# A change to a kernel

A Trainium2 kernel in raw Bass. Each change is traced through the code before it is run; then its result is given, and at the end why.

## The inputs

From the reference program:

~~~python
D_MODEL = 1024
BATCH = 1
SEQ = 256
DEPTH = 2
GRID_W = 64
CTX_LEN = 256
N_MIXERS = 2
Q_BLOCK = 128
NORM_EPS = 1e-6
ROPE_THETA = 10000.0
N_MOD = 6
MLA_HEADS = 8
MLA_Q_RANK = 384
MLA_KV_RANK = 256
MLA_NOPE_DIM = 128
MLA_ROPE_DIM = 64
MLA_V_DIM = 128
GQA_HEADS = 8
GQA_KV_HEADS = 2
GQA_GROUP = GQA_HEADS // GQA_KV_HEADS
GQA_HEAD_DIM = 128
PEER_HEADS = 8
PEER_N_KEYS = 128
PEER_N_EXPERTS = PEER_N_KEYS * PEER_N_KEYS
PEER_KEY_DIM = 256
PEER_HALF_DIM = PEER_KEY_DIM // 2
PEER_TOPK = 16
PEER_CHUNK = 128
kernel_name = 'hybrid_mla_gqa_peer_dit'
_drawn_inputs = setup_inputs
def setup_inputs(seed: int = 0) -> dict:
    key = jax.random.key(seed)
    ks = jax.random.split(key, 64)
    counter = [0]
    def nrm(shape, scale):
        k = ks[counter[0]]
        counter[0] += 1
        return jax.random.normal(k, shape, jnp.float32) * scale
    def gain(n):
        return 1.0 + nrm((n,), 0.02)
    d = D_MODEL
    inp = {
        'x': nrm((BATCH, SEQ, d), 1.0),
        'c': nrm((BATCH, d), 1.0),
        'ctx': nrm((BATCH, CTX_LEN, d), 1.0),
        'c_ctx': nrm((d,), 1.0),
    }
    for i in range(DEPTH):
        pre = 'l%d_' % i
        inp[pre + 'ada_w'] = nrm((d, N_MOD * d), 0.5 * d ** -0.5)
        inp[pre + 'ada_b'] = nrm((N_MOD * d,), 0.01)
        inp[pre + 'norm_mix'] = gain(d)
        inp[pre + 'norm_ffn'] = gain(d)
        if i % N_MIXERS == 0:
            inp[pre + 'mla_w_in'] = nrm((d, MLA_Q_RANK + MLA_KV_RANK + MLA_ROPE_DIM), d ** -0.5)
            inp[pre + 'mla_q_norm'] = gain(MLA_Q_RANK)
            inp[pre + 'mla_w_uq'] = nrm((MLA_Q_RANK, MLA_HEADS * (MLA_NOPE_DIM + MLA_ROPE_DIM)), MLA_Q_RANK ** -0.5)
            inp[pre + 'mla_kv_norm'] = gain(MLA_KV_RANK)
            inp[pre + 'mla_w_ukv'] = nrm((MLA_KV_RANK, MLA_HEADS * (MLA_NOPE_DIM + MLA_V_DIM)), MLA_KV_RANK ** -0.5)
            inp[pre + 'mla_w_o'] = nrm((MLA_HEADS * MLA_V_DIM, d), (MLA_HEADS * MLA_V_DIM) ** -0.5)
        else:
            inp[pre + 'gqa_w_qkv'] = nrm((d, (GQA_HEADS + 2 * GQA_KV_HEADS) * GQA_HEAD_DIM), d ** -0.5)
            inp[pre + 'gqa_q_norm'] = gain(GQA_HEAD_DIM)
            inp[pre + 'gqa_k_norm'] = gain(GQA_HEAD_DIM)
            inp[pre + 'gqa_w_o'] = nrm((GQA_HEADS * GQA_HEAD_DIM, d), (GQA_HEADS * GQA_HEAD_DIM) ** -0.5)
        inp[pre + 'peer_w_query'] = nrm((d, PEER_HEADS * PEER_KEY_DIM), d ** -0.5)
        inp[pre + 'peer_k1'] = nrm((PEER_HEADS, PEER_N_KEYS, PEER_HALF_DIM), PEER_HALF_DIM ** -0.5)
        inp[pre + 'peer_k2'] = nrm((PEER_HEADS, PEER_N_KEYS, PEER_HALF_DIM), PEER_HALF_DIM ** -0.5)
        inp[pre + 'peer_u'] = nrm((PEER_N_EXPERTS, d), d ** -0.5)
        inp[pre + 'peer_v'] = nrm((PEER_N_EXPERTS, d), 1.0)
    inp['norm_out'] = gain(d)
    return inp
def setup_inputs(seed=0):
    import zlib
    import numpy as np
    out = dict(_drawn_inputs(seed))
    spreads = {}
    factors = {'l0_norm_mix': 4.983,
     'l0_mla_q_norm': 7.521,
     'l0_mla_kv_norm': 4.278,
     'l1_ada_b': 2.704,
     'l1_norm_mix': 8.0,
     'l1_gqa_q_norm': 8.0,
     'l1_gqa_k_norm': 8.0,
     'norm_out': 7.697,
     'l1_norm_ffn': 6.757}
    for name, (base, spread) in spreads.items():
        noise = np.random.default_rng([zlib.crc32(name.encode()), seed]).standard_normal(out[name].shape)
        drawn = base * np.exp(spread * noise) if base else spread * noise
        out[name] = __import__('jax').numpy.asarray(drawn.astype(out[name].dtype))
    for name, factor in factors.items():
        out[name] = (out[name] * factor).astype(out[name].dtype)
    return out
~~~

## The kernel

This version passes the check below. Parts that the changes do not touch are left out, as marked.

~~~python
import math
from contextlib import ExitStack
import numpy as np
import concourse.bass as bass
from concourse import mybir
F32, BF16, U32, I32 = mybir.dt.float32, mybir.dt.bfloat16, mybir.dt.uint32, mybir.dt.int32
ALU = mybir.AluOpType
ACT = mybir.ActivationFunctionType
AX = mybir.AxisListType
P = 128
D = 1024
KD = D // P
CTX, SEQ = 256, 256
TOK = CTX + SEQ
NC = TOK // P
CC = CTX // P
EPS = 1e-6
H = 8
NOPE, ROPE = 128, 64
QR, KVR = 384, 256
KQ, KKV = QR // P, KVR // P
HALF = 384
GKV = 2
NKEY = 128
TOPK = 16
MODW = 6 * D
LAYERS = 2
SH_A, SC_A, G_A, SH_F, SC_F, G_F = range(6)
LAT, CON = 0, 1
NEG = -3.0e38
GRP = 4
NG = TOPK // GRP
RING = TOPK
Q = 32
NQ = P // Q
ADA = NQ * 512
ADA_ROUNDS = MODW // ADA
# ... lines 38 to 46 left out
class Kernel:
    def __init__(self, nc, dram, out):
        self.nc, self.dram, self.out = nc, dram, out
        self.names = 0
    def sem(self, name):
        self.names += 1
        handle = self.nc.alloc_semaphore(name=f"{name}_{self.names}")
        self.phase_sems.append(handle)
        return handle
    def lasting_sem(self, name):
        self.names += 1
        return self.ctx.enter_context(self.nc.semaphore(f"{name}_{self.names}"))
    def view(self, region, at, *shape, dtype=None):
        n = int(np.prod(shape))
        v = region[:, at:at + n]
        if dtype is not None:
            v = v.bitcast(dtype)
        if len(shape) == 2:
            v = v.rearrange("p (a b) -> p a b", a=shape[0])
        if len(shape) == 3:
            v = v.rearrange("p (a b c) -> p a b c", a=shape[0], b=shape[1])
        return v
    def build(self):
        nc = self.nc
        with ExitStack() as ctx:
            self.ctx = ctx
            sb = lambda n, s, d=F32: ctx.enter_context(nc.sbuf_tensor(n, s, d))
            self.ident = sb("ident", [P, P])
            self.x = sb("x", [P, NC, D])
            self.h = sb("h", [P, NC * D])
            self.hT = self.view(sb("hT", [P, KD * TOK]), 0, KD, TOK)
            self.arena = sb("arena", [P, RING * 2 * D])
            self.aux = sb("aux", [P, 7296])
            self.small = sb("small", [P, 384 + P])
            self.bank = [ctx.enter_context(nc.psum_tensor(f"bank{i}", [P, 512], F32)) for i in range(8)]
            self.loaded_x = self.lasting_sem("loaded_x")
            self.adaln()
# ... lines 84 to 173 stand in the diff
        bc_loaded, sq_done, mean_done, sqrt_done, h_step, h_ready, nt_done, nt_copied = (
# ... lines 175 to 181 stand in the diff
                        at = layer * MODW + seg * D
                        sp.dma_start(bc[:, 2 * kd + j, :], self.modd[kd:kd + 1, at:at + D].broadcast_to([P, D])).then_inc(bc_loaded, 16)
            def statistics(act):
                for i, c in enumerate(order):
                    if i:
                        act.wait_ge(sq_done, i)
                    nc.scalar.activation(junk, self.x[:, c, :], ACT.Square, accum_out=ssq[:, i:i + 1]).then_inc(sq_done, 1)
                    if i == 0:
                        act.wait_ge(mean_done, 1)
                        nc.scalar.activation(std[:, 0:1], var[:, 0:1], ACT.Sqrt).then_inc(sqrt_done, 1)
                act.wait_ge(mean_done, 2)
                nc.scalar.activation(std[:, 1:], var[:, 1:], ACT.Sqrt).then_inc(sqrt_done, 1)
            def copies(act, i):
                c = order[i]
                for q in range(2):
                    act.wait_ge(nt_done, 2 * i + q + 1)
                    nc.scalar.copy(self.hT[:, 4 * q:4 * q + 4, c * P:(c + 1) * P], banks[q][:].rearrange("p (a b) -> p a b", a=4)).then_inc(nt_copied, 1)
            def rows(dve):
                steps = 0
                for i, c in enumerate(order):
                    if i < 2:
                        n = slice(0, 1) if i == 0 else slice(1, NC)
                        dve.wait_ge(sq_done, 1 if i == 0 else NC)
                        nc.vector.tensor_scalar(var[:, n], ssq[:, n], 1.0 / D, EPS, ALU.mult, ALU.add).then_inc(mean_done, 1)
# ... lines 206 to 208 left out
                        dve.wait_ge(h_step, steps)
                        dve.wait_ge(bc_loaded, 64)
                    hc = self.h[:, c * D:(c + 1) * D]
                    nc.vector.scalar_tensor_tensor(out=hc, in0=self.x[:, c, :], scalar=rstd[:, i:i + 1], in1=bc[:, 2 * kind(c), :],
                                                   op0=ALU.mult, op1=ALU.mult).then_inc(h_step, 1)
                    steps += 1
                    dve.wait_ge(h_step, steps)
                    nc.vector.tensor_tensor(hc, hc, bc[:, 2 * kind(c) + 1, :], ALU.add).then_inc(h_ready, 1)
            def transposes(pe, i):
                c = order[i]
                pe.wait_ge(h_ready, i + 1)
                if i:
                    pe.wait_ge(nt_copied, 2 * i)
                for q in range(2):
                    for k in range(4):
                        kk = 4 * q + k
                        last = nc.tensor.transpose(banks[q][:, k * P:(k + 1) * P], self.h[:, c * D + kk * P:c * D + (kk + 1) * P], self.ident[:])
                    last.then_inc(nt_done, 1)
        return Steps
# ... lines 228 to 234 stand in the diff
        self.rope_cols = v(self.arena, 7168, TOK)
        self.gcol = v(self.small, 80, 5)
        self.w_o = v(self.arena, 12 * 2 * D, H, D)
# ... lines 238 to 246 stand in the diff
        sp.dma_start(self.rope_cols, d["rope_cols"]).then_inc(self.w_up_loaded, 16)
# ... lines 248 to 254 stand in the diff
        kr = v(self.aux, 1536, 2, 2 * ROPE)
        junk = v(self.aux, 1792, 640)
        ssq, var, std, rstd = (v(self.small, 96 + 8 * i, NC, 2) for i in range(4))
        a_done, sq_done, mean_done, sqrt_done, rstd_done = (sem(n) for n in ("a_done", "sq_done", "mean_done", "sqrt_done", "rstd_done"))
        an_ready_a = sem("an_scaled")
        norm = self.norm_steps(0, list(range(NC)), v(self.arena, 0, 4, D), v(self.arena, 4 * D, D))
        an_ready, kr_step, bank_free, t_done, t_copied = (sem(n) for n in ("an_ready", "kr_step", "bank_free", "t_done", "t_copied"))
        with nc.Block() as block:
            @block.sync
            def _(sp):
                norm.load(sp)
                self.mla_weights(sp)
            @block.tensor
            def _(pe):
                pe.wait_ge(self.loaded_x, 32)
                def project(c):
                    norm.transposes(pe, c)
                    if c == 0:
                        pe.wait_ge(self.w_in_loaded, 48)
                    pe.wait_ge(norm.copied, 2 * c + 2)
                    for half in range(2):
                        if c >= 2:
                            pe.wait_ge(bank_free, c - 1)
                        for k in range(KD):
                            last = nc.tensor.matmul(self.bank[2 * (c % 2) + half][:, 0:HALF], hT[:, k, c * P:(c + 1) * P],
                                                    self.w_in[:, k, half * HALF:(half + 1) * HALF], start=(k == 0), stop=(k == KD - 1))
                        last.then_inc(a_done, 1)
                def transposes(c):
# ... lines 283 to 285 left out
                    for j in range(6):
                        last = nc.tensor.transpose(self.bank[4 + j // 3][:, (j % 3) * P:(j % 3 + 1) * P], an[:, c % 2, j * P:(j + 1) * P], self.ident[:])
                        if j % 3 == 2:
                            last.then_inc(t_done, 1)
# ... lines 290 to 316 left out
            def _(dve):
                norm.rows(dve)
                step = 0
                for c in range(NC):
# ... lines 321 to 328 left out
                    dst = an[:, c % 2, QR + KVR:QR + KVR + ROPE]
# ... lines 330 to 342 left out
                    for j in range(6):
                        dve.wait_ge(t_done, 2 * c + j // 3 + 1)
                        src, dst = self.bank[4 + j // 3][:, (j % 3) * P:(j % 3 + 1) * P], cT[:, j, c * P:(c + 1) * P]
# ... lines 346 to 349 left out
    def attention(self, layer, chunks, keys_of, v_rows, score_terms, scale, head_proj=None, pre=None, between=None):
        nc, v, sem = self.nc, self.view, self.sem
# ... lines 352 to 358 left out
        nch = len(chunks)
        units = [(hd, c) for hd in range(H) for c in chunks]
        U = len(units)
        S_BANK, T_BANK, O_BANK = (3, 4), (5, 6), 7
        lo, hi = chunks[0] * P, (chunks[-1] + 1) * P
        with nc.Block() as block:
# ... lines 365 to 372 left out
            def _(pe):
# ... lines 374 to 387 left out
                def transposes(u):
# ... lines 389 to 392 left out
                    for t in range(keys_of(c) // P):
                        last = nc.tensor.transpose(self.bank[T_BANK[u % 2]][:, t * P:(t + 1) * P], probs[:, u % 2, t * P:(t + 1) * P], self.ident[:])
                    last.then_inc(pt_done, 1)
                def values(u):
# ... lines 397 to 401 left out
                    for t in range(n):
                        last = nc.tensor.matmul(self.bank[O_BANK][:, c * P:(c + 1) * P], v_rows(hd, t), pT[:, u % 2, t * P:(t + 1) * P],
# ... lines 404 to 419 left out
            def _(act):
                if pre:
                    pre("act", act)
                def exps(u):
# ... lines 424 to 427 left out
                    nc.scalar.activation(probs[:, u % 2, 0:keys_of(c)], self.bank[S_BANK[u % 2]][:, 0:keys_of(c)], ACT.Exp,
                                         bias=nbias[:, u:u + 1], scale=scale, accum_out=rsum[:, u:u + 1]).then_inc(exp_done, 1)
# ... lines 430 to 445 left out
            def _(dve):
                if pre:
                    pre("dve", dve)
                def maxima(u):
                    c = units[u][1]
                    dve.wait_ge(s_done, u + 1)
                    nc.vector.tensor_reduce(nmax[:, u:u + 1], self.bank[S_BANK[u % 2]][:, 0:keys_of(c)], AX.X, ALU.max, negate=True).then_inc(mx, 1)
                    dve.wait_ge(mx, u + 1)
                    nc.vector.tensor_scalar(nbias[:, u:u + 1], nmax[:, u:u + 1], scale, None, ALU.mult).then_inc(mx_done, 1)
                def normalise(u):
# ... lines 456 to 460 left out
                    nc.vector.tensor_scalar(pr, pr, rinv[:, u:u + 1], None, ALU.mult).then_inc(p_ready, 1)
                def copy_out(hd):
                    dve.wait_ge(pv_done, nch * (hd + 1))
                    nc.vector.tensor_copy(OT[:, hd, lo:hi], self.bank[O_BANK][:, lo:hi]).then_inc(o_copied, 1)
                if head_proj:
                    head_proj("dve", dve, 0, proj_done, s_done)
                for u in range(U + 1):
# ... lines 468 to 473 left out
                    if u > nch and (u - 1) % nch == 0:
                        copy_out((u - 1) // nch - 1)
                    if between:
                        between("dve", dve, u)
                if nch > 1:
                    copy_out(H - 1)
    @phase
    def mla_attention(self):
        nc, v = self.nc, self.view
        cT = self.cT
        V = v(self.arena, 0, NC, D)
        qn, qr, kn = (v(self.arena, 4096 + 1024 * i, 2, TOK) for i in range(3))
# ... lines 486 to 496 stand in the diff
            if who == "pe":
                eng.wait_ge(self.w_up_loaded, 64)
                for c in range(NC):
                    for n in range(2):
                        for k in range(KKV):
                            last = nc.tensor.matmul(self.bank[2 * c + n][:], cT[:, KQ + k, c * P:(c + 1) * P], self.w_uv[:, k, n * 512:(n + 1) * 512],
                                                    start=(k == 0), stop=(k == KKV - 1))
                        last.then_inc(v_done, 1)
                eng.wait_ge(v_copied, 8)
            if who == "act":
                for i in range(0, 8, 2):
                    eng.wait_ge(v_done, i + 1)
                    nc.scalar.copy(V[:, i // 2, 0:512], self.bank[i][:]).then_inc(v_copied, 1)
            if who == "dve":
                for i in range(1, 8, 2):
                    eng.wait_ge(v_done, i + 1)
# ... lines 513 to 540 stand in the diff
                eng.wait_ge(rot_copied, hd + 1)
                return
            if who == "pe":
                done, = sems
                for j in range(3):
                    if j == 0 and hd:
                        eng.wait_ge(qk_copied, 2 * hd)
                    if j == 1 and hd:
                        eng.wait_ge(rot_copied, hd)
                    if j == 2:
                        eng.wait_ge(qk_copied, 2 * hd + 1)
                    src, w, tiles = [(0, self.w_uq[:, :, hd * 256:hd * 256 + 128], KQ), (0, self.w_uq[:, :, hd * 256 + 128:hd * 256 + 256], KQ),
                                     (KQ, self.w_uk[:, :, hd * P:(hd + 1) * P], KKV)][j]
                    for k in range(tiles):
                        last = nc.tensor.matmul(self.bank[j % 2][:], w[:, k, :], cT[:, src + k, :], start=(k == 0), stop=(k == tiles - 1))
                    last.then_inc(done, 1)
                return
            done, s_done = sems
            if hd >= 2:
                eng.wait_ge(s_done, NC * (hd - 1))
            if who == "act":
                for j, dst in ((0, qn), (2, kn)):
                    eng.wait_ge(done, 3 * hd + j + 1)
                    nc.scalar.copy(dst[:, hd % 2, :], self.bank[j % 2][:]).then_inc(qk_copied, 1)
            else:
                eng.wait_ge(done, 3 * hd + 2)
                nc.vector.tensor_tensor(qr[:, hd % 2, :], self.bank[1][:], self.rope_cols, ALU.mult).then_inc(rot_copied, 1)
# ... lines 568 to 572 left out
    def first_queries(self, layer, sp):
# ... lines 574 to 577 left out
        self.first = [(self.wq, self.keys), (v(self.aux, 3712, KD, P), v(self.small, 384, NKEY))]
# ... lines 579 to 581 left out
        self.first_loaded = self.lasting_sem("first_loaded")
# ... lines 583 to 586 left out
    def peer(self, layer, chunks):
        nc, v, sem = self.nc, self.view, self.sem
        nch = len(chunks)
# ... lines 590 to 614 left out
        before = 2 * GRP * 2 * D
# ... lines 616 to 618 left out
        junk = v(self.arena, before + 7 * D, D)
        ssq, var, std, rstd = (v(sm, 360 + 4 * i, NC) for i in range(4))
        kinds = sorted({kind(c) for c in chunks}, reverse=True)
        rows_loaded, y_done, gated, sq_done, mean_done, sqrt_done, h_ready, t_done, t_copied = (
            sem(n) for n in ("rows_loaded", "y_done", "gated", "sq_done", "mean_done", "sqrt_done", "h_ready", "t_done", "t_copied"))
        added, first_q_done, first_q_copied, first_sc_done, first_sc_copied = (
            sem(n) for n in ("added", "first_q_done", "first_q_copied", "first_sc_done", "first_sc_copied"))
        gathered = [sem(f"gathered{k}") for k in range(RING)]
        slots_free, token, idx_ready, dots_done, gelu_done, w_ready, diag_ready, acc_free = (
            sem(n) for n in ("slots_free", "token", "idx_ready", "dots_done", "gelu_done", "w_ready", "diag_ready", "acc_free"))
        chain, top_ready, exp_done, iota_done, gate_loaded = (sem(n) for n in ("chain", "top_ready", "exp_done", "iota_done", "gate_loaded"))
# ... lines 630 to 635 stand in the diff
        qT_slots = 4 // first_jobs
        place = [divmod(i, nch) for i in range(body + 2)]
        def job_of(i, it):
            hd, c = place[i]
            return it * 4 + (2 * hd + c + first_jobs) if c < 2 else None
        def in_turn(norm, rest):
            norm(0)
            rest(0)
            norm(1)
            if nch > 2:
                norm(2)
# ... lines 647 to 650 left out
        with nc.Block() as block:
            @block.sync
            def _(sp):
                for kd in kinds:
                    for dst, seg in ((gate_a[:, kd, :], G_A), (bc[:, 2 * kd, :], SC_F), (bc[:, 2 * kd + 1, :], SH_F)):
                        at = layer * MODW + seg * D
                        sp.dma_start(dst, self.modd[kd:kd + 1, at:at + D].broadcast_to([P, D])).then_inc(rows_loaded, 16)
                for kd in kinds:
                    seg = layer * MODW + G_F * D
                    sp.dma_start(gate_f[:, kd, :], self.modd[kd:kd + 1, seg:seg + D].broadcast_to([P, D])).then_inc(gate_loaded, 16)
                def load(j):
                    sp.wait_ge(q_done, j)
                    sp.dma_start(wq, self.w_query_rows(layer, j)).then_inc(wq_loaded, 16)
                    sp.wait_ge(sc_done, j)
                    sp.dma_start(keys, self.key_rows(layer, j)).then_inc(keys_loaded, 16)
                sp.sem_inc(wq_loaded, 16 * first_jobs)
                sp.sem_inc(keys_loaded, 16 * first_jobs)
                with sp.Fori(0, H // 2) as it:
                    for i in range(body):
# ... lines 670 to 675 stand in the diff
                with pool.Fori(0, H // 2) as it:
                    for i in range(body):
                        pool.wait_ge(idx_ready, it * body + i + 1)
                        pool.sem_inc(token, 1)
                        for g in range(NG):
                            pool.wait_ge(slots_free, it * (body * NG) + i * NG + g + 1)
                            pool.sem_inc(token, 1)
                            for k in range(g * GRP, (g + 1) * GRP):
                                nc.gpsimd.indirect_dma_start(
                                    out=ring[:, k, :], out_offset=None, in_=table,
                                    in_offset=bass.IndirectOffsetOnAxis(ap=idx[:, i % 2, k:k + 1], axis=0)).then_inc(gathered[k], 16)
            @block.tensor
            def _(pe):
                pe.sem_inc(slots_free, 2)
                def project(i, n):
# ... lines 691 to 693 left out
                    for hd in range(H):
                        last = nc.tensor.matmul(self.bank[2 * (i % 2) + n][:], self.hT[:, hd, c * P:(c + 1) * P], self.w_o[:, hd, n * 512:(n + 1) * 512],
                                                start=(hd == 0), stop=(hd == H - 1))
                    last.then_inc(y_done, 1)
                def front(i):
                    c = chunks[i]
                    pe.wait_ge(h_ready, i + 1)
                    if i == nch - 1:
                        pe.sem_inc(slots_free, NG - 2)
                    if i:
                        pe.wait_ge(t_copied, 2 * i)
                    for q in range(2):
                        for k in range(4):
                            kk = 4 * q + k
                            last = nc.tensor.transpose(self.bank[6 + q][:, k * P:(k + 1) * P], self.h[:, c * D + kk * P:c * D + (kk + 1) * P], self.ident[:])
                        last.then_inc(t_done, 1)
# ... lines 710 to 714 left out
                    for j, (weights, sub) in enumerate(self.first):
                        for k in range(KD):
                            last = nc.tensor.matmul(Q_BANK[:, j * P:(j + 1) * P], weights[:, k, :], self.hT[:, k, c * P:(c + 1) * P],
# ... lines 718 to 722 left out
                    for j, (weights, sub) in enumerate(self.first):
                        at = (first_jobs * (i % qT_slots) + j) * P
                        last = nc.tensor.matmul(S_BANK[:, j * NKEY:(j + 1) * NKEY], qT[:, at:at + P], sub, start=True, stop=True)
                    last.then_inc(first_sc_done, 1)
                def query(j):
                    pe.wait_ge(wq_loaded, j * 16 + 16)
                    for k in range(KD):
                        last = nc.tensor.matmul(Q_BANK[:, lo:hi], wq[:, k, :], self.hT[:, k, lo:hi], start=(k == 0), stop=(k == KD - 1))
                    last.then_inc(q_done, 1)
                def score(j):
                    pe.wait_ge(keys_loaded, j * 16 + 16)
                    pe.wait_ge(q_copied, j + 1)
                    for i, c in enumerate(chunks):
                        last = nc.tensor.matmul(S_BANK[:, i * NKEY:(i + 1) * NKEY], qT[:, c * P:(c + 1) * P], keys, start=True, stop=True)
# ... lines 737 to 751 left out
                with pe.Fori(0, H // 2) as it:
                    for i in range(body):
                        j = job_of(i, it)
                        pe.wait_ge(acc_free, it * body + i + 1)
                        for g in range(NG):
                            pe.wait_ge(diag_ready, it * (body * NG) + i * NG + g + 1)
                            for k in range(GRP):
                                kk = g * GRP + k
                                for n in range(2):
                                    last = nc.tensor.matmul(acc[i % 2][n][:], diag[:, (g % 2) * GRP + k, :], ring[:, kk, D + n * 512:D + (n + 1) * 512],
# ... lines 762 to 820 left out
            def _(dve):
# ... lines 822 to 897 left out
                dve.sem_inc(sc_copied, first_jobs)
                dve.wait_ge(h_ready, nch)
                restart()
                dve.wait_ge(gate_loaded, 16 * len(kinds))
                dve.sem_inc(acc_free, 2)
                with dve.Fori(0, H // 2) as it:
                    for i in range(body):
# ... lines 905 to 908 left out
                        for g in range(NG):
                            for k in range(g * GRP, (g + 1) * GRP):
                                dve.wait_ge(gathered[k], unit * 16 + 16)
                                last = nc.vector.tensor_tensor_reduce(
                                    out=ring[:, k, 0:D], in0=ring[:, k, 0:D], in1=self.h[:, chunks[c] * D:(chunks[c] + 1) * D], scale=1.0, scalar=0.0,
                                    op0=ALU.mult, op1=ALU.add, accum_out=a[:, u, k:k + 1])
                            last.then_inc(dots_done, 1)
                            ks = slice(g * GRP, (g + 1) * GRP)
                            dve.wait_ge(gelu_done, unit * NG + g + 1)
                            nc.vector.tensor_tensor(w[:, u, ks], w[:, u, ks], gate[:, u, ks], ALU.mult).then_inc(w_ready, 1)
# ... lines 919 to 923 left out
                        dve.wait_ge(slots_free, unit * NG + 2 * NG)
                        for n in range(2):
                            s = acc[u][n][:]
                            link(nc.vector.tensor_tensor(s, s, gate_f[:, kind(chunks[c]), n * 512:(n + 1) * 512], ALU.mult))
                        for n in range(2):
                            xs = self.x[:, chunks[c], n * 512:(n + 1) * 512]
                            link(nc.vector.tensor_tensor(xs, xs, acc[u][n][:], ALU.add))
                        dve.sem_inc(acc_free, 1)
                        restart()
    def w_query_rows(self, layer, j):
        return self.dram["w_query"][layer, bass.ds(j, 1), :, :].rearrange("a p (k n) -> p (a k) n", k=KD)
    def key_rows(self, layer, j):
# ... lines 936 to 957 stand in the diff
        kT = self.gkT = v(self.arena, 5120, GKV, TOK)
        n1 = v(self.arena, 6144, NQK, P)
        n2 = v(self.arena, 7424, NQK, P)
        n3 = v(self.arena, 8704, NQK, P)
        junk = v(self.aux, 0, NQK, P)
# ... lines 963 to 969 stand in the diff
        def src(i, j):
            b = self.bank[3 * (i % 2) + (2 if j >= H else j // 4)]
            return b[:, (j % 4 if j < H else j - H) * P:((j % 4 if j < H else j - H) + 1) * P]
        sq_before = [sum(len(heads(x)) for x in range(c)) for c in range(NC + 1)]
        t_before = [sum(3 if order[x] >= CC else 1 for x in range(c)) for c in range(NC + 1)]
        with nc.Block() as block:
# ... lines 976 to 982 stand in the diff
                    c = order[i]
                    if i >= 2:
# ... lines 985 to 997 stand in the diff
                    pe.wait_ge(r_ready, i + 1)
                    groups = ([list(range(0, 4)), list(range(4, 8))] if order[i] >= CC else []) + [[8, 9]]
                    for m, g in enumerate(groups):
                        n = t_before[i] + m
                        if n >= 2:
                            pe.wait_ge(t_copied, n - 1)
                        for jj, j in enumerate(g):
                            last = nc.tensor.transpose(self.bank[6 + n % 2][:, jj * P:(jj + 1) * P], n3[:, j, :], self.ident[:])
                        last.then_inc(t_done, 1)
                for i in range(NC):
# ... lines 1008 to 1012 left out
            def _(act):
                norm.statistics(act)
                norm.copies(act, 0)
                for i, c in enumerate(order):
# ... lines 1017 to 1023 left out
                    nc.scalar.copy(V[:, c, :], self.bank[3 * (i % 2) + 2][:, GKV * P:2 * GKV * P]).then_inc(v_copied, 1)
# ... lines 1025 to 1075 left out
    def layer(self, i):
# ... lines 1077 to 1087 left out
    def finish(self):
        nc, v, sem = self.nc, self.view, self.sem
# ... lines 1090 to 1092 left out
        g_loaded, sq_done, mean_done, sqrt_done, rstd_done, o_ready, stored = (
            sem(n) for n in ("g_loaded", "sq_done", "mean_done", "sqrt_done", "rstd_done", "o_ready", "stored"))
        with nc.Block() as block:
# ... lines 1096 to 1111 left out
            def _(dve):
# ... lines 1113 to 1118 left out
                for i in range(2):
                    nc.vector.scalar_tensor_tensor(out=self.h[:, i * D:(i + 1) * D], in0=self.x[:, CC + i, :], scalar=rstd[:, i:i + 1], in1=gain,
                                                   op0=ALU.mult, op1=ALU.mult).then_inc(o_ready, 1)
def rope_tables(rot):
    rows = SEQ // 64
# ... lines 1124 to 1132 left out
def kernel(**inputs):
# ... lines 1134 to 1136 left out
    def tiles(w):
        return w.reshape(w.shape[0] // P, P, -1).transpose(1, 0, 2)
# ... lines 1139 to 1145 left out
    w_in = g["l0_mla_w_in"]
# ... lines 1147 to 1149 left out
    arrays = {
        "c_cols": np.stack([g["c"][0], g["c_ctx"]]).reshape(2, KD, P).transpose(2, 1, 0),
        "tokens": np.concatenate([g["ctx"][0], g["x"][0]]).reshape(NC, P, D).transpose(1, 0, 2),
        "ident": np.eye(P, dtype=np.float32),
        "ada": np.stack([g[f"l{i}_ada_w"].reshape(KD, P, ADA_ROUNDS, ADA).transpose(2, 0, 1, 3).reshape(-1, P, ADA) for i in range(LAYERS)]),
        "ada_b": np.stack([g[f"l{i}_ada_b"] for i in range(LAYERS)]),
        "gains": np.stack([np.concatenate([g[f"l{i}_norm_ffn"], g[f"l{i}_norm_mix"]]).reshape(NQ, 512) for i in range(LAYERS)]),
        "w_in": tiles(np.concatenate([w_in, swap(w_in[:, QR + KVR:], ROPE // 4)], axis=1)),
        "rope_rows": np.concatenate([cos, sin], axis=1).reshape(NC, P, 2 * ROPE).transpose(1, 0, 2),
        "rope_cols": np.concatenate([cos, sin], axis=1).T,
        "gcol": np.concatenate([g["l0_mla_q_norm"].reshape(KQ, P), g["l0_mla_kv_norm"].reshape(KKV, P)]).T,
        "w_uq": tiles(np.concatenate([uq, swap(uqr, ROPE // 4)], axis=2).reshape(QR, H * 256)),
        "w_uk": tiles(ukv[:, :, :P].reshape(KVR, H * P)),
# ... lines 1163 to 1169 stand in the diff
        "w_query": np.stack([ahead(g[f"l{i}_peer_w_query"].reshape(KD, P, 2 * H, P).transpose(2, 1, 0, 3).reshape(2 * H, P, KD * P)) for i in range(LAYERS)]),
        "norm_out": g["norm_out"][None],
    }
    for i in range(LAYERS):
        arrays[f"uv{i}"] = np.concatenate([g[f"l{i}_peer_u"], g[f"l{i}_peer_v"]], axis=1)
    arrays = {k: np.ascontiguousarray(a) for k, a in arrays.items()}
    nc = bacc.Bacc("TRN2", target_bir_lowering=False, num_devices=1)
    dram = {k: nc.dram_tensor(f"in_{k}", a.shape, mybir.dt.from_np(a.dtype), kind="ExternalInput").ap() for k, a in arrays.items()}
    dram["uv"] = [dram[f"uv{i}"] for i in range(LAYERS)]
    out = nc.dram_tensor("out", (1, SEQ, D), F32, kind="ExternalOutput").ap()
# ... lines 1180 to 1182 left out
~~~

## The check

Each version is built for the chip and then run in the instruction-level simulator with its race detector on. The run must end, and the outputs must be finite and agree with the reference within bounds. A version can fail by a data race, a semaphore race, a deadlock, NaN or inf, wrong values, a read of memory that it has not written, or a refusal by the build. The simulator fills memory that was never written with NaN and refuses most reads of bytes that still belong to an earlier tile. The race detector takes semaphore waits and drains, with what follows from them, as order. Queue order serves between TensorE's matmuls and transposes, except in the row-tile case below; on another engine it does not order a compute instruction's write after an earlier compute instruction's read, whatever the distance. It also counts as data races, when nothing orders them, two engines on one PSUM bank and 32-partition quadrant, reads included; two matmuls from different row tiles of one tiling mode into one bank and quadrant; and two Pool instructions in which different Q7 cores both read or both write the same 16 partitions, the cores being counted from each operand's start partition. A wait on an engine's compute instruction covers its earlier compute instructions. Most reads of SBUF or PSUM bytes last written under another tensor's name are refused, padding included.

## Change 1, to the kernel above

~~~diff
--- before.py
+++ after.py
@@ -84,90 +84,81 @@
             self.layer(0)
             self.layer(1)
             self.finish()
-    def ada_places(self, layer, rows_at, gains_at):
-        self.rows = self.view(rows_at[0], rows_at[1], ADA_ROUNDS, 512)
-        self.gains = gains_at[0][:, gains_at[1]:gains_at[1] + 512]
-        self.ada_rows_loaded = self.sem("ada_rows_loaded")
-        self.ada_sum, self.ada_added, self.ada_done = self.sem("ada_sum"), self.sem("ada_added"), self.sem("ada_done")
-        self.mod_stored[layer] = self.lasting_sem("mod_stored")
-    def ada_load_rows(self, layer, eng):
-        bias = self.dram["ada_b"][layer:layer + 1, :].rearrange("o (i s n) -> s o i n", s=NQ, n=512)
+    def ada_columns(self, vector, i):
+        return vector[:, i * ADA:(i + 1) * ADA].rearrange("k (s n) -> s k n", s=NQ)
+    def ada_load_rows(self, layer, i, rows, eng, loaded):
+        bias = self.ada_columns(self.dram["ada_b"][layer:layer + 1, :], i)
         for s in range(NQ):
-            eng.dma_start(self.rows[s * Q:(s + 1) * Q], bias[s].broadcast_to([Q, ADA_ROUNDS, 512])).then_inc(self.ada_rows_loaded, 16)
-            eng.dma_start(self.gains[s * Q:(s + 1) * Q], self.dram["gains"][layer, s:s + 1, :].broadcast_to([Q, 512])).then_inc(self.ada_rows_loaded, 16)
-    def ada_store(self, layer, eng):
-        eng.wait_ge(self.ada_done, 5)
-        dst = self.modd[:, layer * MODW:(layer + 1) * MODW].rearrange("k (i s n) -> s k i n", s=NQ, n=512)
+            eng.dma_start(rows[s * Q:(s + 1) * Q], bias[s].broadcast_to([Q, 512])).then_inc(loaded, 16)
+    def ada_load_gains(self, layer, gains, eng, loaded):
         for s in range(NQ):
-            eng.dma_start(dst[s], self.rows[s * Q:s * Q + 2]).then_inc(self.mod_stored[layer], 16)
+            eng.dma_start(gains[s * Q:(s + 1) * Q], self.dram["gains"][layer, s:s + 1, :].broadcast_to([Q, 512])).then_inc(loaded, 16)
+    def ada_store(self, layer, i, rows, eng, stored):
+        dst = self.ada_columns(self.modd[:, layer * MODW:(layer + 1) * MODW], i)
+        for s in range(NQ):
+            eng.dma_start(dst[s], rows[s * Q:s * Q + 2]).then_inc(stored, 16)
     def ada_products(self, bank, k, weights):
         for s in range(NQ):
             last = self.nc.tensor.matmul(bank[s * Q:(s + 1) * Q, :], self.cs[:, k, :], weights[:, s * 512:(s + 1) * 512],
                                          start=(k == 0), stop=(k == KD - 1))
         return last
-    def ada_add(self, bank, i):
-        r = self.rows[:, i, :]
-        return self.nc.vector.tensor_tensor(r, r, bank[:], ALU.add)
-    def ada_scales(self, dve):
-        for i, seg in ((0, SC_A), (2, SC_F)):
-            first = seg * D // 512 - i * NQ
-            r = self.rows[first * Q:(first + 2) * Q, i, :]
-            self.nc.vector.scalar_tensor_tensor(out=r, in0=r, scalar=1.0, in1=self.gains[first * Q:(first + 2) * Q, :],
-                                                op0=ALU.add, op1=ALU.mult).then_inc(self.ada_done, 1)
-        dve.sem_inc(self.ada_done, 3)
+    def ada_finish(self, dve, i, n, bank, rows, gains, bank_read, scaled):
+        self.nc.vector.tensor_tensor(rows, rows, bank[:], ALU.add).then_inc(bank_read, 1)
+        dve.wait_ge(bank_read, n + 1)
+        for at, seg in ((0, SC_A), (2, SC_F)):
+            if i == at:
+                first = (seg * D - i * ADA) // 512 * Q
+                r = rows[first:first + 2 * Q]
+                self.nc.vector.scalar_tensor_tensor(out=r, in0=r, scalar=1.0, in1=gains[first:first + 2 * Q], op0=ALU.add, op1=ALU.mult).then_inc(scaled, 1)
     def ada_weights(self, layer, i, k):
         return self.dram["ada"][layer, bass.ds(i * KD + k, 1), :, :].rearrange("a p n -> p (a n)")
     @phase
     def adaln(self):
         nc, d, v = self.nc, self.dram, self.view
         slots = v(self.arena, 0, KD, ADA)
+        rows, gains = self.aux[:, 0:512], self.aux[:, 512:1024]
         self.cs = v(self.aux, 7040, KD, Q)
         cols = v(self.small, 0, KD, 2)
         sem = self.sem
-        loaded_c, silu_done, cs_zero = sem("loaded_c"), sem("silu_done"), sem("cs_zero")
+        loaded_c, silu_done, cs_zero, rows_loaded, w_used, bank_read, scaled, stored = (
+            sem(n) for n in ("loaded_c", "silu_done", "cs_zero", "rows_loaded", "w_used", "bank_read", "scaled", "stored"))
         w_loaded = [sem(f"w_loaded{k}") for k in range(KD)]
-        w_free, bank_free = sem("w_free"), sem("bank_free")
         self.modd = nc.dram_tensor("mod_rows", (2, LAYERS * MODW), F32, kind="Internal").ap()
-        self.mod_stored = [None] * LAYERS
-        self.ada_places(0, (self.aux, 0), (self.aux, 1536))
+        self.mla_places()
         bank = self.bank[0]
         with nc.Block() as block:
             @block.sync
             def _(sp):
-                with sp.Fori(0, ADA_ROUNDS) as it:
-                    for k in range(KD):
-                        sp.wait_ge(w_free, it * KD + k + 1)
-                        sp.dma_start(slots[:, k, :], self.ada_weights(0, it, k)).then_inc(w_loaded[k], 16)
-                self.ada_store(0, sp)
-                sp.wait_ge(self.mod_stored[0], 16 * NQ)
+                for k in range(KD):
+                    sp.dma_start(slots[:, k, :], self.ada_weights(0, 0, k)).then_inc(w_loaded[k], 16)
+                sp.dma_start(self.w_in, d["w_in"]).then_inc(self.w_in_loaded, 16)
+                sp.dma_start(self.rope_rows, d["rope_rows"]).then_inc(self.w_in_loaded, 16)
+                sp.dma_start(self.gcol, d["gcol"]).then_inc(self.w_in_loaded, 16)
+                sp.wait_ge(scaled, 1)
+                self.ada_store(0, 0, rows, sp, stored)
+                sp.wait_ge(stored, 16 * NQ)
             @block.scalar
             def _(act):
                 act.dma_start(cols, d["c_cols"]).then_inc(loaded_c, 16)
-                self.ada_load_rows(0, act)
+                act.dma_start(self.x[:], d["tokens"]).then_inc(self.loaded_x, 16)
+                self.ada_load_rows(0, 0, rows, act, rows_loaded)
+                self.ada_load_gains(0, gains, act, rows_loaded)
                 act.dma_start(self.ident[:], d["ident"]).then_inc(self.loaded_x, 16)
-                act.dma_start(self.x[:], d["tokens"]).then_inc(self.loaded_x, 16)
                 act.wait_ge(loaded_c, 16)
                 act.wait_ge(cs_zero, 1)
                 nc.scalar.activation(self.cs[:, :, 0:2], cols, ACT.Silu).then_inc(silu_done, 1)
             @block.tensor
             def _(pe):
-                pe.sem_inc(w_free, KD)
                 pe.wait_ge(silu_done, 1)
-                with pe.Fori(0, ADA_ROUNDS) as it:
-                    pe.wait_ge(bank_free, it + 1)
-                    for k in range(KD):
-                        pe.wait_ge(w_loaded[k], it * 16 + 16)
-                        self.ada_products(bank, k, slots[:, k, :]).then_inc(w_free, 1)
+                for k in range(KD):
+                    pe.wait_ge(w_loaded[k], 16)
+                    self.ada_products(bank, k, slots[:, k, :]).then_inc(w_used, 1)
             @block.vector
             def _(dve):
                 nc.vector.memset(self.cs, 0.0).then_inc(cs_zero, 1)
-                dve.sem_inc(bank_free, 1)
-                dve.wait_ge(self.ada_rows_loaded, 32 * NQ)
-                for i in range(ADA_ROUNDS):
-                    dve.wait_ge(w_free, (i + 2) * KD)
-                    self.ada_add(bank, i).then_inc(bank_free, 1)
-                dve.wait_ge(bank_free, 1 + ADA_ROUNDS)
-                self.ada_scales(dve)
+                dve.wait_ge(rows_loaded, 32 * NQ)
+                dve.wait_ge(w_used, KD)
+                self.ada_finish(dve, 0, 0, bank, rows, gains, bank_read, scaled)
     def norm_steps(self, layer, order, bc, junk):
         nc, sem = self.nc, self.sem
         ssq, var, std, rstd = (self.view(self.small, 64 + 4 * i, NC) for i in range(4))
@@ -175,7 +166,7 @@
             sem(n) for n in ("bc_loaded", "sq_done", "mean_done", "sqrt_done", "h_step", "h_ready", "nt_done", "nt_copied"))
         banks = self.bank[6], self.bank[7]
         class Steps:
-            copied = nt_copied
+            copied, ready = nt_copied, h_ready
             def load(sp):
                 for kd in dict.fromkeys(kind(c) for c in order):
                     for j, seg in enumerate((SC_A, SH_A)):
@@ -228,7 +219,7 @@
     def mla_places(self):
         v = self.view
         self.w_in = v(self.arena, 21504, KD, 2 * HALF)
-        self.rope_rows = v(self.arena, 7680, NC, 2 * ROPE)
+        self.rope_rows = v(self.arena, 27648, NC, 2 * ROPE)
         self.w_uq = v(self.arena, 11264, KQ, H * 256)
         self.w_uk = v(self.arena, 17408, KKV, H * P)
         self.w_uv = v(self.arena, 19456, KKV, H * P)
@@ -238,9 +229,6 @@
         self.w_in_loaded, self.w_up_loaded, self.w_o_loaded = self.lasting_sem("w_in_loaded"), self.lasting_sem("w_up_loaded"), self.lasting_sem("w_o_loaded")
     def mla_weights(self, sp):
         d = self.dram
-        sp.dma_start(self.w_in, d["w_in"]).then_inc(self.w_in_loaded, 16)
-        sp.dma_start(self.rope_rows, d["rope_rows"]).then_inc(self.w_in_loaded, 16)
-        sp.dma_start(self.gcol, d["gcol"]).then_inc(self.w_in_loaded, 16)
         sp.dma_start(self.w_uq, d["w_uq"]).then_inc(self.w_up_loaded, 16)
         sp.dma_start(self.w_uk, d["w_uk"]).then_inc(self.w_up_loaded, 16)
         sp.dma_start(self.w_uv, d["w_uv"]).then_inc(self.w_up_loaded, 16)
@@ -248,7 +236,6 @@
     @phase
     def mla_in(self):
         nc, v, sem = self.nc, self.view, self.sem
-        self.mla_places()
         hT, rr = self.hT, self.rope_rows
         cT = self.cT = v(self.arena, 8192, 6, TOK)
         an = v(self.aux, 0, 2, 2 * HALF)
@@ -486,11 +473,17 @@
         v_done, v_copied = self.sem("v_done"), self.sem("v_copied")
         qk_copied, rot_copied = self.sem("qk_copied"), self.sem("rot_copied")
         ada_slots = [v(self.h, 0, ADA), v(self.h, ADA, ADA), v(self.arena, 21504, ADA)]
+        ada_gains = self.arena[:, 23552:24064], self.aux[:, 6272:6784]
+        rows_at = (self.aux[:, 3200:3712], self.arena[:, 24064:24576]) + tuple(self.aux[:, 4736 + 512 * i:5248 + 512 * i] for i in range(3))
+        rounds = [(0, 1), (0, 2), (1, 0), (1, 1), (1, 2)]
         w_loaded = [self.sem(f"ada_loaded{i}") for i in range(len(ada_slots))]
-        w_used, bank_read = self.sem("ada_used"), self.sem("ada_bank_read")
-        self.ada_places(1, (self.aux, 4736), (self.arena, 21504 + ADA))
+        w_used, bank_read, scaled, rows_loaded, stored = (self.sem(n) for n in ("ada_used", "ada_bank_read", "ada_scaled", "ada_rows_loaded", "ada_stored"))
         ada_bank = self.bank[2]
-        steps = ADA_ROUNDS * KD
+        steps = len(rounds) * KD
+        ada_first, ada_last = 2, H * NC - 2
+        def ada_steps(u):
+            n, m = max(u - ada_first, 0), ada_last - ada_first
+            return range(min(n * steps // m, steps), min((n + 1) * steps // m, steps)) if u >= ada_first else range(0)
         def pre(who, eng):
             if who == "sp":
                 eng.dma_start(self.w_o, self.dram["w_o0"]).then_inc(self.w_o_loaded, 16)
@@ -513,28 +506,32 @@
                     nc.vector.tensor_copy(V[:, i // 2, 512:1024], self.bank[i][:]).then_inc(v_copied, 1)
         def between(who, eng, u):
             if who == "sp":
-                self.ada_load_rows(1, eng)
+                for (layer, i), rows in zip(rounds, rows_at):
+                    self.ada_load_rows(layer, i, rows, eng, rows_loaded)
+                for layer in range(LAYERS):
+                    self.ada_load_gains(layer, ada_gains[layer], eng, rows_loaded)
                 for n in range(steps):
+                    layer, i = rounds[n // KD]
                     if n >= len(ada_slots):
                         eng.wait_ge(w_used, n - len(ada_slots) + 1)
-                    eng.dma_start(ada_slots[n % len(ada_slots)], self.ada_weights(1, n // KD, n % KD)).then_inc(w_loaded[n % len(ada_slots)], 16)
-                self.ada_store(1, eng)
-                eng.wait_ge(self.mod_stored[1], 16 * NQ)
-            if who == "pe" and 3 <= u < 3 + steps:
-                n = u - 3
-                eng.wait_ge(w_loaded[n % len(ada_slots)], 16 * (n // len(ada_slots) + 1))
-                if n and n % KD == 0:
-                    eng.wait_ge(bank_read, n // KD)
-                self.ada_products(ada_bank, n % KD, ada_slots[n % len(ada_slots)]).then_inc(w_used, 1)
-            if who == "dve" and u > 3 and (u - 2) % KD == 0 and (u - 2) // KD <= ADA_ROUNDS:
-                i = (u - 2) // KD - 1
-                if i == 0:
-                    eng.wait_ge(self.ada_rows_loaded, 32 * NQ)
-                eng.wait_ge(w_used, (i + 1) * KD)
-                self.ada_add(ada_bank, i).then_inc(bank_read, 1)
-                if i == ADA_ROUNDS - 1:
-                    eng.wait_ge(bank_read, ADA_ROUNDS)
-                    self.ada_scales(eng)
+                    eng.dma_start(ada_slots[n % len(ada_slots)], self.ada_weights(layer, i, n % KD)).then_inc(w_loaded[n % len(ada_slots)], 16)
+                eng.wait_ge(bank_read, len(rounds))
+                eng.wait_ge(scaled, 3)
+                for (layer, i), rows in zip(rounds, rows_at):
+                    self.ada_store(layer, i, rows, eng, stored)
+                eng.wait_ge(stored, 16 * NQ * len(rounds))
+            for n in ada_steps(u):
+                if who == "pe":
+                    eng.wait_ge(w_loaded[n % len(ada_slots)], 16 * (n // len(ada_slots) + 1))
+                    if n and n % KD == 0:
+                        eng.wait_ge(bank_read, n // KD)
+                    self.ada_products(ada_bank, n % KD, ada_slots[n % len(ada_slots)]).then_inc(w_used, 1)
+                if who == "dve" and n % KD == KD - 1:
+                    r = n // KD
+                    if r == 0:
+                        eng.wait_ge(rows_loaded, 16 * NQ * (len(rounds) + LAYERS))
+                    eng.wait_ge(w_used, n + 1)
+                    self.ada_finish(eng, rounds[r][1], r, ada_bank, rows_at[r], ada_gains[rounds[r][0]], bank_read, scaled)
         def head_proj(who, eng, hd, *sems):
             if who == "scores":
                 eng.wait_ge(qk_copied, 2 * hd + 2)
@@ -630,6 +627,8 @@
         wq_loaded, keys_loaded, q_done, q_copied, sc_done, sc_copied = (
             sem(n) for n in ("wq_loaded", "keys_loaded", "q_done", "q_copied", "sc_done", "sc_copied"))
         table = self.dram["uv"][layer]
+        if layer == 0:
+            self.gqa_places()
         acc = ((self.bank[0], self.bank[1]), (self.bank[2], self.bank[3]))
         Q_BANK, S_BANK = self.bank[4], self.bank[5]
         first_jobs = 2 * lead
@@ -670,6 +669,10 @@
                         j = job_of(i, it)
                         if j is not None:
                             load(j)
+                if layer == 0:
+                    for g in (1, 2):
+                        sp.wait_ge(slots_free, H * nch * NG + g + 1)
+                        self.gqa_weights(sp, g)
             @block.gpsimd
             def _(pool):
                 nc.gpsimd.iota(iota_i, pattern=[[1, TOPK]], base=0, channel_multiplier=0).then_inc(iota_done, 1)
@@ -936,22 +939,22 @@
         return self.dram["keys"][layer, bass.ds(j, 1), :, :].rearrange("a p n -> p (a n)")
     def gqa_places(self):
         v = self.view
-        self.w_qkv = v(self.arena, 9984, KD, (H + 2 * GKV) * P)
-        self.rope_g = v(self.arena, 22272, NC, 2 * P)
-        self.gain_g = v(self.arena, 23296, 2, P)
+        self.w_qkv = v(self.arena, 6 * 2 * D, 3, KD, 512)
+        self.rope_g = v(self.arena, 9984, NC, 2 * P)
+        self.gain_g = v(self.arena, 11008, 2, P)
         self.w_o = v(self.arena, 12 * 2 * D, H, D)
         self.w_qkv_loaded, self.w_o_loaded = self.lasting_sem("w_qkv_loaded"), self.lasting_sem("w_o_loaded")
-    def gqa_weights(self, sp):
-        d = self.dram
-        sp.dma_start(self.w_qkv, d["w_qkv"]).then_inc(self.w_qkv_loaded, 16)
-        sp.dma_start(self.rope_g, d["rope_g"]).then_inc(self.w_qkv_loaded, 16)
-        sp.dma_start(self.gain_g, d["gain_g"].broadcast_to([P, 2 * P]).rearrange("p (a b) -> p a b", a=2)).then_inc(self.w_qkv_loaded, 16)
-        sp.dma_start(self.w_o, d["w_o1"]).then_inc(self.w_o_loaded, 16)
+    def gqa_weights(self, sp, g):
+        d, loaded = self.dram, self.w_qkv_loaded
+        if g == 1:
+            sp.dma_start(self.rope_g, d["rope_g"]).then_inc(loaded, 16)
+            sp.dma_start(self.gain_g, d["gain_g"].broadcast_to([P, 2 * P]).rearrange("p (a b) -> p a b", a=2)).then_inc(loaded, 16)
+        for n in {1: (0,), 2: (1, 2)}[g]:
+            sp.dma_start(self.w_qkv[:, n], d["w_qkv"][:, n]).then_inc(loaded, 16)
     @phase
     def gqa_in(self):
         nc, v, sem = self.nc, self.view, self.sem
         NQK = H + GKV
-        self.gqa_places()
         order = list(range(CC, NC)) + list(range(CC))
         V = self.gV = v(self.arena, 0, NC, GKV * P)
         qT = self.gqT = v(self.arena, 1024, H, TOK)
@@ -963,7 +966,7 @@
         ssq, var, std, rstd = (v(self.small, 128 + 40 * i, NC, NQK) for i in range(4))
         a_done, sq_done, chain, mean_done, sqrt_done, bank_free, r_ready, t_done, t_copied, v_copied = (
             sem(n) for n in ("a_done", "sq_done", "chain", "mean_done", "sqrt_done", "bank_free", "r_ready", "t_done", "t_copied", "v_copied"))
-        norm = self.norm_steps(1, order, v(self.aux, 3200, 4, D), v(self.aux, 1280, D))
+        norm = self.norm_steps(1, order, v(self.arena, 12 * 2 * D, 4, D), v(self.aux, 1280, D))
         def heads(i):
             c = order[i]
             return list(range(NQK)) if c >= CC else list(range(H, NQK))
@@ -976,7 +979,8 @@
             @block.sync
             def _(sp):
                 norm.load(sp)
-                self.gqa_weights(sp)
+                sp.wait_ge(norm.ready, NC)
+                sp.dma_start(self.w_o, self.dram["w_o1"]).then_inc(self.w_o_loaded, 16)
             @block.tensor
             def _(pe):
                 def project(i):
@@ -985,13 +989,13 @@
                         pe.wait_ge(t_copied, t_before[i - 1])
                     norm.transposes(pe, i)
                     if i == 0:
-                        pe.wait_ge(self.w_qkv_loaded, 48)
+                        pe.wait_ge(self.w_qkv_loaded, 80)
                     pe.wait_ge(norm.copied, 2 * i + 2)
                     if i >= 2:
                         pe.wait_ge(bank_free, i - 1)
                     for n in ((0, 1, 2) if c >= CC else (2,)):
                         for k in range(KD):
-                            last = nc.tensor.matmul(self.bank[3 * (i % 2) + n][:], self.hT[:, k, c * P:(c + 1) * P], self.w_qkv[:, k, n * 512:(n + 1) * 512],
+                            last = nc.tensor.matmul(self.bank[3 * (i % 2) + n][:], self.hT[:, k, c * P:(c + 1) * P], self.w_qkv[:, n, k, :],
                                                     start=(k == 0), stop=(k == KD - 1))
                     last.then_inc(a_done, 1)
                 def transposes(i):
@@ -1163,7 +1167,7 @@
         "w_uv": tiles(ukv[:, :, P:].reshape(KVR, H * P)),
         "w_o0": tiles(g["l0_mla_w_o"]),
         "w_o1": tiles(g["l1_gqa_w_o"]),
-        "w_qkv": tiles(g["l1_gqa_w_qkv"]),
+        "w_qkv": tiles(g["l1_gqa_w_qkv"]).reshape(P, KD, 3, 512).transpose(0, 2, 1, 3),
         "rope_g": np.concatenate([gcos, gsin], axis=1).reshape(NC, P, 2 * P).transpose(1, 0, 2),
         "gain_g": np.concatenate([g["l1_gqa_q_norm"], g["l1_gqa_k_norm"]])[None],
         "keys": np.stack([ahead(np.stack([g[f"l{i}_peer_k1"], g[f"l{i}_peer_k2"]], axis=1).transpose(0, 1, 3, 2).reshape(2 * H, P, NKEY)) for i in range(LAYERS)]),
~~~

### Trace

1. Inventory, in diff order.
 - `ada_*` helpers now work one round at a time (`rows`, `gains`, `stored` passed in). `mod_stored` is removed.
 - `adaln` runs round (0,0) only, calls `mla_places`, and issues the `w_in`, `rope_rows` and `gcol` loads.
 - `Steps` also exports `ready = h_ready`.
 - `rope_rows` moves to arena 27648. `mla_weights` loses three loads, and `mla_in` loses `mla_places`.
 - `mla_attention` runs five rounds, with rows in aux 3200 and 4736 to 6272 and arena 24064, gains in arena 23552 and aux 6272, and a schedule `ada_steps(u)`.
 - `peer` at layer 0 calls `gqa_places()`, and its sync stream ends with `gqa_weights(sp, g)`.
 - `gqa_places` moves `w_qkv`, `rope_g` and `gain_g`. `gqa_in` moves its `bc`, loads `w_o` late and waits for 80. The DRAM layout of `w_qkv` follows.

2. Round 0 in `adaln`. ADA is 2048, so round 0 holds SH_A and SC_A. For `at=0`, first = 1024 // 512 * 32 = 64, so partitions 64:128 are scaled; gains there are the second 1024 of the vector, `norm_mix`. `rows_loaded` gets 4 + 4 DMAs, 128 in all, and the wait is `32 * NQ` = 128. `w_used` reaches 8 = KD. `ada_finish` waits `bank_read` 1 between the add and the scaling. The store waits `scaled` 1, which covers the add too, and `stored` is awaited at 64. The following `norm.load` reads only SC_A and SH_A, both in round 0. Sound.

3. Does the early `w_in` load hit something live? `slots` fill arena 0 to 16384; `w_in` is 21504 to 27648; `rope_rows` is 27648 to 28160. In `mla_in`, `bc` and `junk` end at 5120, `cT` is 8192 to 11264, and the up weights end at 21504. `gcol` is small 80 to 85, past the norm statistics at 64 to 80. The semaphore is lasting and the wait of 48 matches three DMAs. Nothing collides.

4. Five rounds. `steps` = 40, `ada_first` = 2, `ada_last` = 30, m = 28. u=2 gives [0], u=3 [1], u=4 [2,3], u=7 [7], u=8 [8,9], u=13 [15,16], u=29 [38,39], u=30 empty. All 40 run. Slot reuse: load n waits `w_used` n-2, so step n-3 is finished. `rows_loaded` gets 28 DMAs = 448, equal to 16*4*(5+2). `scaled` is bumped by (0,2), (1,0), (1,2): 3, as awaited. `stored` is awaited at 320, matching 20 DMAs.

5. Bank 2 in the rounds: step 8r waits `bank_read` r before overwriting, and the add waits `w_used` n+1. The Trainium skill's PSUM page counts engines sharing a bank and quadrant as colliding; these two waits separate TensorE and VectorE. `pre` ends with `eng.wait_ge(v_copied, 8)` before any round.

6. Can u=13 block? TensorE finishes step 15, then waits `bank_read` 2 inside the same call, while VectorE reaches that add only after its work of u=13, including `copy_out(2)`, which needs `pv_done` 12, hence `values(11)`. If the TensorE loop runs `values(u-1)`, unit 11 was finished at u=12. The loop body (lines 404 to 419) is left out, so this point stays open and is given little weight. Step pairs 7/8, 23/24 and 31/32 lie in different trips.

7. Places of rows in the attention phase: arena 21504 to 23552 slot, 23552 to 24064 gains, 24064 to 24576 rows, then `w_o` at 24576; these abut exactly. Aux 3200 to 3712 abuts the first-query weights at 3712 to 4736; 6272 to 6784 lies below `cs` at 7040. Other aux users are among left-out lines.

8. Early GQA weights. Ring group g is arena 8192g to 8192(g+1). Group 1 (8192 to 16384) holds `rope_g` 9984 to 11008, `gain_g` to 11264, and `w_qkv` part 0 at 12288 to 16384. Group 2 holds parts 1 and 2, 16384 to 24576. `slots_free` starts with 2 + (NG-2) = 4, so after the last unit's group g it is H*nch*NG + g + 1, exactly the wait. Those slots are not gathered into again, and VectorE's dots precede the diagonals that TensorE used. Closed.

9. `gqa_in`: n3 ends at 8704 + 1280 = 9984, where `rope_g` starts. DMAs on `w_qkv_loaded`: 2 + 1 + 2 = 5, so 80. Layout (P,3,KD,512) agrees with `self.w_qkv[:, n, k, :]`. `bc` is now 24576 to 28672, inside the later `w_o`; `sp.wait_ge(norm.ready, NC)` waits for the fourth `h_ready`, whose add is the last reader of `bc`. Closed.

10. What else does the moved `gqa_places()` do? It executes `self.w_qkv_loaded, self.w_o_loaded = self.lasting_sem(...), self.lasting_sem(...)`. In `peer(0)` this now runs near the `table` line, before the block is traced. `project` in that block reads `self.w_o`, whose view is the same arena range 24576 to 32768. The data there came from `eng.dma_start(self.w_o, self.dram["w_o0"]).then_inc(self.w_o_loaded, 16)` in the previous phase, on the semaphore of `mla_places`.

11. Who waits for that load? The Trainium skill's DMA page states that only the full completion count shows that the data has landed, so the passing version likely has a wait on `w_o_loaded` before `project`. No printed line of `mla_attention` awaits it: `pre` for TensorE waits only `w_up_loaded` and `v_copied`. `project` has three left-out lines (691 to 693) directly before its matmuls, its first consumer in either layer. The waiting line itself is not printed.

12. If the wait names `self.w_o_loaded` in `peer`, the new handle is bound at layer 0. Its only increment is `sp.dma_start(self.w_o, self.dram["w_o1"]).then_inc(self.w_o_loaded, 16)` in `gqa_in`, a later phase. TensorE would wait for 16 with the count at 0; `y_done` never comes, VectorE never gates, and the block never ends. Previously `gqa_places` ran in `gqa_in`, after `peer(0)` had been traced. Layer 1 would be consistent.

13. Weighing. Counts, ring slots and round arithmetic close. The leading fault is the rebinding of `w_o_loaded` before the layer-0 `project`, which would stop on every schedule if its wait stands in `peer`; u=13 is a weaker candidate of the same kind. The left-out wait keeps some doubt. The forecast is a deadlock in the first `peer`.

Verdict before the run: it deadlocks (chance of passing: 27 in 100).

### Result

The version deadlocked.

~~~text
DeadlockException: Deadlock detected!
simulate(): machine quiescent with 56 timeline(s) still parked — deadlock:
  core 0 I-2141: parked on SemWait { wait: SyncWait { sync_type: semaphore, id: 137, ant_name: Some("idx_ready_97"), wait_mode: sem_ge_reg, wait_value: None, wait_reg: Some("Pool_tmp_2138") }, receive_overhead_ns: 8 }
  core 0 I-2690: parked on SemWait { wait: SyncWait { sync_type: semaphore, id: 155, ant_name: Some("w_o_loaded_115"), wait_mode: sem_ge_imm, wait_value: Some(16), wait_reg: None }, receive_overhead_ns: 29 }
  core 0 I-3370: parked on SemWait { wait: SyncWait { sync_type: semaphore, id: 110, ant_name: Some("added_74"), wait_mode: sem_ge_imm, wait_value: Some(2), wait_reg: None }, receive_overhead_ns: 8 }
[cut]
~~~

## Trying a fix

Step 12 found this fault: the message parks an instruction on `w_o_loaded_115` for an immediate 16, the handle that `gqa_places()` now binds in layer 0's `peer`, with its load still in `gqa_in`. A repair must keep the handle of `mla_places` until that `peer` is traced.

~~~diff
--- before.py
+++ after.py
@@ -944,5 +944,5 @@
         self.gain_g = v(self.arena, 11008, 2, P)
         self.w_o = v(self.arena, 12 * 2 * D, H, D)
-        self.w_qkv_loaded, self.w_o_loaded = self.lasting_sem("w_qkv_loaded"), self.lasting_sem("w_o_loaded")
+        self.w_qkv_loaded = self.lasting_sem("w_qkv_loaded")
     def gqa_weights(self, sp, g):
         d, loaded = self.dram, self.w_qkv_loaded
@@ -956,4 +956,5 @@
         nc, v, sem = self.nc, self.view, self.sem
         NQK = H + GKV
+        self.w_o_loaded = self.lasting_sem("w_o_loaded")
         order = list(range(CC, NC)) + list(range(CC))
         V = self.gV = v(self.arena, 0, NC, GKV * P)
~~~

Layer 0's `peer` waits again on the semaphore that the `w_o0` load raises, and `gqa_in` binds a fresh one before its `w_o1` load, so layer 1 also counts one DMA to 16. The early `w_qkv` loads keep their lasting semaphore. `self.w_o` is rebound to the same range, which is harmless. The semaphore count is unchanged. The remaining risk is a fault behind the deadlock, in the early loads or the moved `bc`; the printed counts and ranges close. Chance of passing: 87 in 100.

The patched version passed the check.

The run confirms that the deadlock is gone and that no second fault shows in the simulator; the patched version was not run on a chip. The patch cures the fault: the wait names the semaphore of its own load again. It gives up nothing of the change, neither the early `w_qkv` loads nor the late `w_o1` load. The new handle could equally be bound lower in `gqa_in`, as long as that is before the `w_o1` load is built.

## Why change 1 failed

`self.w_o_loaded` is a Python attribute that is read when an instruction is built, so a wait and its load must be built while it holds one handle. That rule comes from the code. Before the change, `gqa_places` ran inside `gqa_in`, after `peer(0)` had been built. A chip run (not run) would hang too: the Trainium skill's page on hangs lists unsatisfiable semaphore waits as a cause.

The trace in hindsight. The forecast was right. Steps 10 to 12 decided it, and they hold.

Step 12 rested on a wait whose line is left out; the parked instruction settles that `peer(0)` waits on the new handle, though not on which line. Step 6 left u=13 open because the TensorE loop is not printed. The patched version keeps the same `ada_steps` schedule and passes, so that second candidate is no fault in the simulator. Its pass also shows no fault in the simulator from step 7's other aux users, or from the `slots_free` count of step 8, whose per-group increments are not printed.

To carry over. When a setup helper that rebinds semaphore attributes is moved earlier in build order, list every wait built after the new call, and check that each still names the handle which its load was built to increment.
